# A change to a kernel

A Trainium2 kernel in Tile. Each change is traced through the code before it is run; then its result is given, and at the end why.

## The inputs

From the reference program:

~~~python
D_MODEL = 1024
BATCH = 1
SEQ = 1024
DEPTH = 1
EXPAND = 2
D_MIX = EXPAND * D_MODEL
HEAD_DIM = 64
D_SSD = D_MIX // 2
D_SB = D_MIX - D_SSD
N_SSD_HEADS = D_SSD // HEAD_DIM
N_SB_HEADS = D_SB // HEAD_DIM
SSD_GROUPS = 2
SSD_STATE = 128
CONV_WIDTH = 4
D_CONV = D_SSD + 2 * SSD_GROUPS * SSD_STATE
SSD_CHUNK = 128
SB_BLOCK = 128
D_FF = -(-8 * D_MODEL // (3 * 256)) * 256
N_MOD = 6
EPS = 1e-6
IN_SPLITS = [int(s) for s in np.cumsum([D_SSD, D_CONV, N_SSD_HEADS, D_SB, D_SB])]
D_IN_PROJ = IN_SPLITS[-1] + D_SB
kernel_name = "hymba_ssd_stickbreaking_adaln_block"
_drawn_inputs = setup_inputs
def setup_inputs(seed: int = 0) -> dict:
    key = jax.random.key(seed)
    ks = jax.random.split(key, 24)
    f32 = jnp.float32
    nrm = lambda k, shape, s: jax.random.normal(k, shape, f32) * s
    dt0 = jnp.exp(jax.random.uniform(ks[8], (DEPTH, N_SSD_HEADS), f32,
                                     float(np.log(1e-3)), float(np.log(1e-1))))
    dt_bias = dt0 + jnp.log(-jnp.expm1(-dt0))
    return {
        "x": nrm(ks[0], (BATCH, SEQ, D_MODEL), 1.0),
        "c": nrm(ks[1], (BATCH, D_MODEL), 1.0),
        "w_ada": nrm(ks[2], (DEPTH, D_MODEL, N_MOD * D_MODEL), 0.5 * D_MODEL ** -0.5),
        "b_ada": nrm(ks[3], (DEPTH, N_MOD * D_MODEL), 0.01),
        "norm1_w": 1.0 + nrm(ks[4], (DEPTH, D_MODEL), 0.02),
        "w_in": nrm(ks[5], (DEPTH, D_MODEL, D_IN_PROJ), D_MODEL ** -0.5),
        "conv_w": nrm(ks[6], (DEPTH, CONV_WIDTH, D_CONV), CONV_WIDTH ** -0.5),
        "conv_b": nrm(ks[7], (DEPTH, D_CONV), 0.01),
        "dt_bias": dt_bias,
        "a_log": jnp.log(jax.random.uniform(ks[9], (DEPTH, N_SSD_HEADS), f32, 1.0, 16.0)),
        "d_skip": 1.0 + nrm(ks[10], (DEPTH, N_SSD_HEADS), 0.02),
        "ssd_norm_w": 1.0 + nrm(ks[11], (DEPTH, D_SSD), 0.02),
        "q_norm_w": 1.0 + nrm(ks[12], (DEPTH, HEAD_DIM), 0.02),
        "k_norm_w": 1.0 + nrm(ks[13], (DEPTH, HEAD_DIM), 0.02),
        "w_out": nrm(ks[14], (DEPTH, D_MIX, D_MODEL), D_MIX ** -0.5),
        "norm2_w": 1.0 + nrm(ks[15], (DEPTH, D_MODEL), 0.02),
        "w_gate": nrm(ks[16], (DEPTH, D_MODEL, D_FF), D_MODEL ** -0.5),
        "w_up": nrm(ks[17], (DEPTH, D_MODEL, D_FF), D_MODEL ** -0.5),
        "w_down": nrm(ks[18], (DEPTH, D_FF, D_MODEL), D_FF ** -0.5),
    }
def setup_inputs(seed=0):
    import zlib
    import numpy as np
    out = dict(_drawn_inputs(seed))
    spreads = {}
    factors = {'b_ada': 4.602,
     'norm1_w': 8.0,
     'conv_b': 47.218,
     'd_skip': 64.0,
     'ssd_norm_w': 24.376,
     'q_norm_w': 8.0,
     'k_norm_w': 8.0,
     'norm2_w': 8.0}
    for name, (base, spread) in spreads.items():
        noise = np.random.default_rng([zlib.crc32(name.encode()), seed]).standard_normal(out[name].shape)
        drawn = base * np.exp(spread * noise) if base else spread * noise
        out[name] = __import__('jax').numpy.asarray(drawn.astype(out[name].dtype))
    for name, factor in factors.items():
        out[name] = (out[name] * factor).astype(out[name].dtype)
    return out
~~~

## The kernel

This version passes the check below. Parts that the changes do not touch are left out, as marked.

~~~python
from contextlib import ExitStack
import concourse.bass as bass
import concourse.tile as tile
from concourse import mybir
from concourse.masks import make_identity
F32 = mybir.dt.float32
F32R = mybir.dt.float32r
I32 = mybir.dt.int32
AF = mybir.ActivationFunctionType
ALU = mybir.AluOpType
PSUM = bass.MemoryType.PSUM
DRAM = bass.MemoryType.DRAM
P = 128
S = 1024
D = 1024
KT = D // P
TB = S // P
H = 16
HD = 64
# ... lines 20 to 24 left out
def build(tc, t, dbg=None, stop=None):
    nc = tc.nc
    dbg = dbg or {}
    dma = nc.sync.dma_start
    st = ExitStack()
    def mm(out, lhsT, rhs, start, stop):
        nc.tensor.matmul(out, lhsT, rhs, start=start, stop=stop)
    def mm3(out, sh, sl, mh, ml, start, stop):
        mm(out, sh, mh, start, False)
        mm(out, sh, ml, False, False)
        mm(out, sl, mh, False, stop)
    def f32(ap):
        return ap.bitcast(F32)
    def lo_of(lo, src, hi):
        nc.vector.tensor_tensor(out=lo, in0=src, in1=f32(hi), op=ALU.subtract)
    x_d = t["x"][0]
    w_ada = t["w_ada"][0]
    w_in = t["w_in"][0]
    w_out = t["w_out"][0]
    w_gate, w_up, w_down = t["w_gate"][0], t["w_up"][0], t["w_down"][0]
    def kview(w, c0, n):
        return w[:, c0:c0 + n].rearrange("(k p) c -> p k c", p=P)
    const = st.enter_context(tc.tile_pool(name="const", bufs=1))
# ... lines 48 to 56 stand in the diff
    nc.gpsimd.memset(ones, 1.0)
    tri = const.tile([P, P], F32, name="tri")
    nc.gpsimd.affine_select(out=tri, in_=ones, compare_op=ALU.is_ge, fill=0.0, base=0,
                            pattern=[[1, P]], channel_multiplier=-1)
    sfx = const.tile([P, P], F32, name="sfx")
    nc.gpsimd.affine_select(out=sfx, in_=ones, compare_op=ALU.is_ge, fill=0.0, base=-1,
                            pattern=[[-1, P]], channel_multiplier=1)
    cols0 = const.tile([P, 80], F32, name="cols0")
    cols1 = const.tile([P, 62], F32, name="cols1")
    badaT = cols0[:, 8:56]
    n1T, n2T, ssdnT = cols0[:, 56:64], cols0[:, 64:72], cols0[:, 72:80]
    convw, convb = cols1[:, 0:48], cols1[:, 48:60]
    qnw, knw = cols1[:, 60:61], cols1[:, 61:62]
    cond = const.tile([P, KT], F32, name="cond")
    modT = const.tile([P, 32], F32, name="modT")
    sc2 = const.tile([P, KT], F32, name="sc2")
    sh2 = modT[:, 8:16]
    tiny = st.enter_context(tc.tile_pool(name="tiny", bufs=2))
    def rsqrt(n, src, scale, tag):
        v = tiny.tile([P, n], F32, tag=tag + "v", name="rs_v")
        y = tiny.tile([P, n], F32, tag=tag + "y", name="rs_y")
        u = tiny.tile([P, n], F32, tag=tag + "u", name="rs_u")
        nc.vector.tensor_scalar(out=v, in0=src, scalar1=scale, scalar2=EPS, op0=ALU.mult, op1=ALU.add)
        nc.vector.tensor_scalar(out=y.bitcast(I32), in0=v.bitcast(I32), scalar1=-0.5,
                                scalar2=RSQRT_MAGIC, op0=ALU.mult, op1=ALU.add)
        for _ in range(3):
            nc.vector.tensor_tensor(out=u, in0=y, in1=y, op=ALU.mult)
            nc.vector.scalar_tensor_tensor(out=u, in0=u, scalar=-0.5, in1=v, op0=ALU.mult, op1=ALU.mult)
            nc.vector.scalar_tensor_tensor(out=y, in0=u, scalar=1.5, in1=y, op0=ALU.add, op1=ALU.mult)
        return y
    apool = st.enter_context(tc.tile_pool(name="apool", bufs=16))
    def page(name):
        return apool.tile([P, S], F32R, tag="page", name=name)
    hh = [page(f"hh{k}") for k in range(KT)]
    hl = [page(f"hl{k}") for k in range(KT)]
    xw = ExitStack()
    xwp = xw.enter_context(tc.tile_pool(name="xwp", bufs=3))
    psx = xw.enter_context(tc.tile_pool(name="psx", bufs=4, space=PSUM))
    xw_tiles = {}
    def load_x_weights(g, b):
        fb = [4 * g, 4 * g + 1, 4 * g + 2, 4 * g + 3, 8 + g, 10 + g][b]
        c0 = D + fb * P
        raw = xwp.tile([P, KT, P], F32, tag="xraw", bufs=2, name="xraw")
        hi = xwp.tile([P, KT, P], F32R, tag="xhi", name="xhi")
        lo = xwp.tile([P, KT, P], F32R, tag="xlo", name="xlo")
        dma(out=raw, in_=kview(w_in, c0, P))
        for k2 in range(0, KT, 4):
            s = slice(k2, k2 + 4)
            nc.scalar.copy(hi[:, s], raw[:, s])
            lo_of(lo[:, s], raw[:, s], hi[:, s])
        xw_tiles[g, b] = (hi, lo, fb)
    with tc.tile_pool(name="start", bufs=1) as sp, tc.tile_pool(name="ps0", bufs=1, space=PSUM) as ps0:
        rows0 = sp.tile([80, P], F32, name="rows0")
        dma(out=rows0[0:8, :], in_=t["c"][0].rearrange("(r p) -> r p", p=P))
        dma(out=rows0[8:56, :], in_=t["b_ada"][0].rearrange("(r p) -> r p", p=P))
        dma(out=rows0[56:64, :], in_=t["norm1_w"][0].rearrange("(r p) -> r p", p=P))
        dma(out=rows0[64:72, :], in_=t["norm2_w"][0].rearrange("(r p) -> r p", p=P))
        dma(out=rows0[72:80, :], in_=t["ssd_norm_w"][0].rearrange("(r p) -> r p", p=P))
# ... lines 115 to 127 left out
        dma(out=rows1[0:48, :], in_=t["conv_w"][0].rearrange("j (r p) -> (j r) p", p=P))
        dma(out=rows1[48:60, :], in_=t["conv_b"][0].rearrange("(r p) -> r p", p=P))
# ... lines 130 to 132 left out
        for rows, n, cols in ((rows0, 80, cols0), (rows1, 62, cols1)):
            pt = ps0.tile([P, 512], F32, tag="tr", bufs=2, name="pt")
            nc.tensor.transpose(out=pt[:, :n], in_=rows, identity=ident[:n, :n])
            nc.vector.tensor_copy(cols, pt[:, :n])
        nc.vector.tensor_scalar(out=qnw, in0=qnw, scalar1=HD ** -0.5, scalar2=None, op0=ALU.mult)
        nc.scalar.activation(cond, cols0[:, 0:8], AF.Sigmoid)
        nc.vector.tensor_tensor(out=cond, in0=cond, in1=cols0[:, 0:8], op=ALU.mult)
        ssq = sp.tile([P, TB], F32, name="ssq")
        for i in range(0, TB, 2):
            for ii in (i, i + 1):
                junk = sp.tile([P, D], F32, tag="junk", name="junk")
                nc.scalar.activation(junk, xt[ii], AF.Square, accum_out=ssq[:, ii:ii + 1])
            r = rsqrt(2, ssq[:, i:i + 2], 1.0 / D, "n1")
            for ii in (i, i + 1):
# ... lines 147 to 161 stand in the diff
            nc.vector.scalar_tensor_tensor(out=scc, in0=pc[:, 2:4], scalar=1.0,
                                           in1=badaT[:, 8 + 2 * j:10 + 2 * j], op0=ALU.add, op1=ALU.add)
            nc.vector.tensor_tensor(out=scc, in0=scc, in1=n1T[:, 2 * j:2 * j + 2], op=ALU.mult)
            for kk in range(2):
                k = 2 * j + kk
                for half in range(2):
                    pt = ps0.tile([P, 512], F32, tag="tr", bufs=2, name="pt")
                    for i in range(4):
                        nc.tensor.transpose(out=pt[:, i * P:(i + 1) * P],
                                            in_=xt[4 * half + i][:, k * P:(k + 1) * P], identity=ident)
# ... lines 172 to 178 stand in the diff
            dma(out=dbg["hT"][0, k], in_=f32(hh[k]))
            dma(out=dbg["hT"][1, k], in_=f32(hl[k]))
    if stop == "hT":
        xw.close(); st.close(); return
    def x_matmuls(g, bs):
        res = {}
        for b in bs:
            for half in range(2):
                res[b, half] = psx.tile([P, 512], F32, tag="px", name="px")
        def one(b, half, k):
            hi, lo, _ = xw_tiles[g, b]
            s = slice(half * 512, half * 512 + 512)
# ... lines 191 to 201 left out
    def x_block(g, bs):
        res = x_matmuls(g, bs)
        for b in bs:
            fb = xw_tiles[g, b][2]
            u = xwp.tile([P, S + 3], F32, tag="xu", bufs=2, name="xu")
            nc.gpsimd.memset(u[:, 0:3], 0.0)
            for half in range(2):
                nc.scalar.copy(u[:, 3 + 512 * half:515 + 512 * half], res[b, half])
            v = xwp.tile([P, S], F32, tag="xv", bufs=2, name="xv")
            nc.gpsimd.tensor_scalar(out=v, in0=u[:, 0:S], scalar1=convw[:, fb:fb + 1],
                                    scalar2=convb[:, fb:fb + 1], op0=ALU.mult, op1=ALU.add)
            for j in range(1, 4):
                nc.vector.scalar_tensor_tensor(out=v, in0=u[:, j:j + S], scalar=convw[:, 12 * j + fb:12 * j + fb + 1],
                                               in1=v, op0=ALU.mult, op1=ALU.add)
            sg = xwp.tile([P, S], F32, tag="xsg", bufs=1, name="xsg")
            nc.scalar.activation(sg, v, AF.Sigmoid)
# ... lines 218 to 260 stand in the diff
    dtw = dtt.tile([P, KT, H], F32, name="dtw")
    dma(out=dtw, in_=kview(w_in, 2560, H))
    dtw2 = dtt.tile([P, KT, 2 * H], F32R, name="dtw2")
    nc.scalar.copy(dtw2[:, :, 0:H], dtw)
    lo_of(dtw2[:, :, H:], dtw, dtw2[:, :, 0:H])
    dtu = dtt.tile([2 * H, S], F32, name="dtu")
    for half in range(2):
        s = slice(half * 512, half * 512 + 512)
        pu = ps("pu")
        for k in range(KT):
            mm(pu[0:2 * H, :], dtw2[:, k], hh[k][:, s], k == 0, False)
# ... lines 272 to 280 left out
        dma(out=bc16[:, i], in_=t[n].broadcast_to([P, H]))
# ... lines 282 to 285 left out
        nc.scalar.activation(a, x, AF.Sigmoid, scale=-1.0)
# ... lines 287 to 315 left out
    mm(pcs[:, CH:2 * CH], sfx, adt, True, True)
    mm(pcs[:, 2 * CH:3 * CH], ones, adt, True, True)
    cs = dtp.tile([P, CH], F32, name="cs")
    nc.vector.tensor_copy(cs, pcs[:, 0:CH])
    ex3 = dtp.tile([P, 3 * CH], F32, name="ex3")
    pos_exp(ex3, pcs[:, 0:3 * CH], 3 * CH, "x")
    ecs, edec, etot = ex3[:, 0:CH], ex3[:, CH:2 * CH], ex3[:, 2 * CH:]
    ptc = ps("ptc")
    nc.tensor.transpose(out=ptc[:, 0:CH], in_=cs, identity=ident)
    csT = dtt.tile([P, CH], F32, name="csT")
    nc.scalar.copy(csT, ptc[:, 0:CH])
# ... lines 327 to 333 stand in the diff
        for k in range(KT):
            raw = zp.tile([P, 512], F32, tag="zraw", bufs=3, name="zraw")
            w = zp.tile([P, 2, 512], F32R, tag="zw", bufs=8, name="zw")
            dma(out=raw, in_=w_in[k * P:(k + 1) * P, g * 512:(g + 1) * 512])
            nc.scalar.copy(w[:, 0], raw)
            lo_of(w[:, 1], raw, w[:, 0])
            res.append(w)
        return res
    def h8(ap):
        return ap.rearrange("p (h d) -> p h d", d=HD)
    def hb(col):
        return col.unsqueeze(2).to_broadcast([P, 8, HD])
    def ssd_group(g):
        zw = load_z_weights(g)
        prev = None
        for c in range(TB):
            tok = slice(c * P, (c + 1) * P)
            hc = slice(c * H + g * 8, c * H + g * 8 + 8)
            xc = sq.tile([P, 6, P], F32, tag="xc", bufs=2, name="xc")
            dma(out=xc, in_=xbc_s[g, :, :, tok].rearrange("b p t -> p b t"))
            BT, CT = xc[:, 4], xc[:, 5]
            pt = ps("pt")
            nc.tensor.transpose(out=pt[:, 0:P], in_=BT, identity=ident)
            mm(pt[:, P:2 * P], BT, CT, True, True)
            btok = sq.tile([P, P], F32, tag="btok", name="btok")
            nc.scalar.copy(btok, pt[:, 0:P])
            scT = sq.tile([P, P], F32, tag="scT", name="scT")
            nc.vector.tensor_tensor(out=scT, in0=pt[:, P:2 * P], in1=tri, op=ALU.mult)
            px = ps("px_t")
            for i in range(4):
# ... lines 364 to 370 stand in the diff
            if prev is not None:
                pyo = ps("pyo")
                mm(pyo, CT, prev, True, True)
                yo = sq.tile([P, 512], F32, tag="yo", bufs=1, name="yo")
                nc.vector.tensor_tensor(out=h8(yo), in0=h8(pyo), in1=hb(ecs[:, hc]), op=ALU.mult)
                nc.vector.tensor_tensor(out=yy, in0=yy, in1=yo, op=ALU.add)
            if c + 1 < TB:
                pst = ps("pst")
                mm(pst, btok, xdd, True, True)
                new = sq.tile([P, 512], F32, tag="state", name="state")
                if prev is None:
                    nc.scalar.copy(new, pst)
                else:
                    nc.vector.tensor_tensor(out=h8(new), in0=h8(prev), in1=hb(etot[:, hc]), op=ALU.mult)
                    nc.vector.tensor_tensor(out=new, in0=new, in1=pst, op=ALU.add)
                prev = new
            pyd = ps("pyd")
            for q in range(2):
                seg = sq.tile([P, 4, P], F32, tag="seg", bufs=3, name="seg")
                r0 = (c * H + g * 8 + q * 4) * P
# ... lines 391 to 399 stand in the diff
                    mm(pyd[:, hs], seg[:, i], xdt[:, hs], True, True)
            nc.vector.tensor_tensor(out=yy, in0=yy, in1=pyd, op=ALU.add)
            pz = psx.tile([P, 512], F32, tag="px", name="pz")
            for k in range(KT):
                mm3(pz, hh[k][:, tok], hl[k][:, tok], zw[k][:, 0], zw[k][:, 1], k == 0, k == KT - 1)
            sz = sq.tile([P, 512], F32, tag="sz", bufs=2, name="sz")
# ... lines 406 to 421 stand in the diff
        x_block(1, (b,))
    ssd_group(1)
    if "yssd" in dbg:
        dma(out=dbg["yssd"], in_=yssd_s)
        dma(out=dbg["dt"], in_=dtv)
    ssd.close()
    xw.close()
# ... lines 429 to 467 stand in the diff
                pp = psp.tile([P, 512], F32, tag="pp", name="pp")
# ... lines 469 to 504 stand in the diff
        a = (n // 2 + P - 1) // P * P
        return [(a, n), (0, a)]
    def attention(p):
        for hd in range(2):
            kp = kp_t[p, hd]
            for i in range(4):
                ws = []
                for qb in (2 * i, 2 * i + 1):
                    n = (qb + 1) * P
                    big = "b" if n > 512 else "s"
                    be = ap2.tile([P, 1024 if big == "b" else 512], F32, tag="be" + big, name="be")
                    pr = ap2.tile([P, 1028 if big == "b" else 516], F32, tag="pr" + big, name="pr")
                    nc.gpsimd.memset(pr[:, n:n + 1], 0.0)
                    qc = slice((qb & 1) * P, (qb & 1) * P + P)
                    for c0, c1 in chunks(n):
                        pl = psl.tile([P, 512], F32, tag="pl", name="pl")
                        mm(pl[:, 0:c1 - c0], qs_t[p, i][:, hd, 0, qc], kp[:, c0:c1], True, False)
                        mm(pl[:, 0:c1 - c0], qs_t[p, i][:, hd, 1, qc], kp[:, c0:c1], False, True)
                        nc.scalar.activation(pr[:, c0:c1], pl[:, 0:c1 - c0], AF.Sigmoid, scale=-1.0)
                        nc.scalar.activation(be[:, c0:c1], pl[:, 0:c1 - c0], AF.Sigmoid)
                    rev = pr[:, 0:n][:, ::-1]
                    nc.vector.tensor_tensor_scan(out=rev, data0=rev, data1=idz[:, S - n:][:, ::-1], initial=0.0,
                                                 op0=ALU.mult, op1=ALU.max)
                    nc.vector.tensor_tensor(out=be[:, 0:n], in0=be[:, 0:n], in1=pr[:, 1:n + 1], op=ALU.mult)
                    ws.append(be)
                wts = []
                for jp in range(i + 1):
                    pt = pst_.tile([P, 512], F32, tag="pt", name="ptw")
                    for j2 in range(2):
                        js = slice((2 * jp + j2) * P, (2 * jp + j2 + 1) * P)
                        if jp < i or j2 == 0:
                            nc.tensor.transpose(out=pt[:, j2 * 256:j2 * 256 + P], in_=ws[0][:, js], identity=ident)
                            nc.tensor.transpose(out=pt[:, j2 * 256 + P:j2 * 256 + 256], in_=ws[1][:, js], identity=ident)
# ... lines 538 to 541 left out
                    wl = ap2.tile([P, 512], F32R, tag="wtl", bufs=4, name="wtl")
                    nc.scalar.copy(wh[:, 0:m], pt[:, 0:m])
                    lo_of(wl[:, 0:m], pt[:, 0:m], wh[:, 0:m])
                    wts.append((wh, wl))
                pa = psa.tile([P, 512], F32, tag="pa", name="pa")
                for j in range(2 * i + 2):
                    sv = v_t[p, j // 2][:, j & 1, hd]
                    wh, wl = wts[j // 2]
                    if j < 2 * i + 1:
                        o, c = pa[:, 0:256], slice((j & 1) * 256, (j & 1) * 256 + 256)
                    else:
# ... lines 553 to 651 stand in the diff
    dma(out=g2b, in_=mod_rows[:, 3 * D:4 * D].broadcast_to([P, D]))
    a_t = {}
    def gate_up(f):
        hi = fp2.tile([P, KT, 2, P], F32R, tag="ghi", name="ghi")
        lo = fp2.tile([P, KT, 2, P], F32R, tag="glo", name="glo")
        for k4 in range(0, KT, 4):
            raw = fp2.tile([P, 4, 2, P], F32, tag="graw", bufs=2, name="graw")
            s = slice(k4, k4 + 4)
            dma(out=raw[:, :, 0], in_=kview(w_gate, f * P, P)[:, s])
            dma(out=raw[:, :, 1], in_=kview(w_up, f * P, P)[:, s])
            nc.scalar.copy(hi[:, s], raw)
            lo_of(lo[:, s], raw, hi[:, s])
        for half in range(2):
            s = slice(half * 512, half * 512 + 512)
            pg = psg.tile([P, 512], F32, tag="gu", name="pg")
# ... lines 667 to 679 left out
    def down(fs, last):
        for ct in range(2):
            cs_ = slice(ct * 512, ct * 512 + 512)
# ... lines 683 to 691 left out
            for i in range(TB):
                po = pso.tile([P, 512], F32, tag="po", name="pdn")
# ... lines 694 to 724 left out
~~~

## The check

Each version is built for the chip and then run in the instruction-level simulator with its race detector on. The run must end, and the outputs must be finite and agree with the reference within bounds. A version can fail by a data race, a semaphore race, a deadlock, NaN or inf, wrong values, a read of memory that it has not written, or a refusal by the build. The simulator fills memory that was never written with NaN and refuses most reads of bytes that still belong to an earlier tile. Tile gives a tile its slot at its first write; tiles of one tag take their slots in the order in which the code first writes them, while other ready work may be reordered; a deadlock over slots is found when the kernel is built. The race detector takes semaphore waits and drains, with what follows from them, as order. Queue order serves between TensorE's matmuls and transposes, except in the row-tile case below; on another engine it does not order a compute instruction's write after an earlier compute instruction's read, whatever the distance. It also counts as data races, when nothing orders them, two engines on one PSUM bank and 32-partition quadrant, reads included; two matmuls from different row tiles of one tiling mode into one bank and quadrant; and two Pool instructions in which different Q7 cores both read or both write the same 16 partitions, the cores being counted from each operand's start partition. A wait on an engine's compute instruction covers its earlier compute instructions. Most reads of SBUF or PSUM bytes last written under another tensor's name are refused, padding included.

## Change 1, to the kernel above

~~~diff
--- before.py
+++ after.py
@@ -48,9 +48,9 @@
     dram = st.enter_context(tc.tile_pool(name="dram", bufs=1, space=DRAM))
     xbc_s = dram.tile([NG, 6, P, S], F32, name="xbc_s")
     csT_s = dram.tile([P, P], F32, name="csT_s")
-    yssd_s = dram.tile([D, S], F32, name="yssd_s")
+    yssd_s = dram.tile([TB, P, KT, P], F32, name="yssd_s")
     mod_s = dram.tile([32, P], F32, name="mod_s")
-    ysb_s = dram.tile([D, S], F32, name="ysb_s")
+    ysb_s = dram.tile([TB, 2, 2, HD, KT, P], F32, name="ysb_s")
     ident = const.tile([P, P], F32, name="ident")
     make_identity(nc, ident)
     ones = const.tile([P, P], F32, name="ones")
@@ -147,15 +147,20 @@
                 nc.vector.tensor_scalar(out=xt[ii], in0=xt[ii], scalar1=r[:, ii - i:ii - i + 1],
                                         scalar2=None, op0=ALU.mult)
         for j in range(4):
-            acc = sp.tile([P, 512], F32, tag="acc", bufs=2, name="acc")
             raw = ada_raw[j].rearrange("p k a b -> p k (a b)")
-            nc.vector.tensor_scalar(out=acc, in0=raw[:, 0], scalar1=cond[:, 0:1], scalar2=None, op0=ALU.mult)
-            for k in range(1, KT):
-                nc.vector.scalar_tensor_tensor(out=acc, in0=raw[:, k], scalar=cond[:, k:k + 1], in1=acc,
-                                               op0=ALU.mult, op1=ALU.add)
             pc = ps0.tile([P, 4], F32, tag="pc", bufs=2, name="pc")
-            for i in range(4):
-                mm(pc[:, i:i + 1], acc[:, i * P:(i + 1) * P], ones[:, 0:1], True, True)
+            if j < 2:
+                for i in range(4):
+                    for k in range(KT):
+                        mm(pc[:, i:i + 1], raw[:, k, i * P:(i + 1) * P], cond[:, k:k + 1], k == 0, k == KT - 1)
+            else:
+                acc = sp.tile([P, 512], F32, tag="acc", bufs=2, name="acc")
+                nc.vector.tensor_scalar(out=acc, in0=raw[:, 0], scalar1=cond[:, 0:1], scalar2=None, op0=ALU.mult)
+                for k in range(1, KT):
+                    nc.vector.scalar_tensor_tensor(out=acc, in0=raw[:, k], scalar=cond[:, k:k + 1], in1=acc,
+                                                   op0=ALU.mult, op1=ALU.add)
+                for i in range(4):
+                    mm(pc[:, i:i + 1], acc[:, i * P:(i + 1) * P], ones[:, 0:1], True, True)
             shc = sp.tile([P, 2], F32, tag="shc", bufs=4, name="shc")
             scc = sp.tile([P, 2], F32, tag="scc", bufs=4, name="scc")
             nc.vector.tensor_tensor(out=shc, in0=pc[:, 0:2], in1=badaT[:, 2 * j:2 * j + 2], op=ALU.add)
@@ -172,7 +177,7 @@
                     s = slice(half * 512, half * 512 + 512)
                     hf = sp.tile([P, 512], F32, tag="hf", bufs=3, name="hf")
                     nc.scalar.activation(hf, pt, AF.Identity, scale=scc[:, kk:kk + 1], bias=shc[:, kk:kk + 1])
-                    nc.vector.tensor_copy(hh[k][:, s], hf)
+                    nc.scalar.copy(hh[k][:, s], hf)
                     lo_of(hl[k][:, s], hf, hh[k][:, s])
     if "hT" in dbg:
         for k in range(KT):
@@ -218,43 +223,12 @@
             nc.vector.tensor_tensor(out=v, in0=v, in1=sg, op=ALU.mult)
             dma(out=xbc_s[g, b], in_=v)
     x_block(0, (4, 5))
-    for b in range(4):
-        load_x_weights(0, b)
-        x_block(0, (b,))
-    if "xbc" in dbg:
-        for b in (4, 5, 0, 1, 2, 3):
-            load_x_weights(1, b)
-            x_block(1, (b,))
-        dma(out=dbg["xbc"], in_=xbc_s)
-    if stop == "xbc":
-        xw.close(); st.close(); return
-    with tc.tile_pool(name="adap", bufs=1) as adp, tc.tile_pool(name="psad", bufs=1, space=PSUM) as psad:
-        for j in range(8):
-            c0 = 2 * D + 512 * j
-            acc = adp.tile([P, 512], F32, tag="acc", bufs=2, name="acc")
-            for k in range(KT):
-                raw = adp.tile([P, 512], F32, tag="raw", bufs=8, name="adaraw")
-                dma(out=raw, in_=w_ada[k * P:(k + 1) * P, c0:c0 + 512])
-                if k == 0:
-                    nc.vector.tensor_scalar(out=acc, in0=raw, scalar1=cond[:, 0:1], scalar2=None, op0=ALU.mult)
-                else:
-                    nc.vector.scalar_tensor_tensor(out=acc, in0=raw, scalar=cond[:, k:k + 1], in1=acc,
-                                                   op0=ALU.mult, op1=ALU.add)
-            pc = psad.tile([P, 4], F32, tag="pc", bufs=2, name="pc")
-            for i in range(4):
-                mm(pc[:, i:i + 1], acc[:, i * P:(i + 1) * P], ones[:, 0:1], True, True)
-            nc.vector.tensor_tensor(out=modT[:, 4 * j:4 * j + 4], in0=pc, in1=badaT[:, 16 + 4 * j:20 + 4 * j], op=ALU.add)
-        nc.vector.scalar_tensor_tensor(out=sc2, in0=modT[:, 16:24], scalar=1.0, in1=n2T, op0=ALU.add, op1=ALU.mult)
-        pg = psad.tile([P, P], F32, tag="pg", name="pgt")
-        nc.tensor.transpose(out=pg[0:32, :], in_=modT, identity=ident)
-        gT = adp.tile([32, P], F32, name="gT")
-        nc.vector.tensor_copy(gT, pg[0:32, :])
-        dma(out=mod_s, in_=gT)
     ssd = ExitStack()
+    zp = ssd.enter_context(tc.tile_pool(name="zp", bufs=1))
     dtp = ssd.enter_context(tc.tile_pool(name="dtp", bufs=1))
     dtx = ExitStack()
     dtt = dtx.enter_context(tc.tile_pool(name="dtt", bufs=1))
-    pss = ssd.enter_context(tc.tile_pool(name="pss", bufs=4, space=PSUM))
+    pss = ssd.enter_context(tc.tile_pool(name="pss", bufs=4, space=PSUM, reuse_waits="tile"))
     CH = TB * H
     def ps(name):
         return pss.tile([P, 512], F32, tag="ps", name=name)
@@ -327,7 +301,38 @@
     dma(out=csT_s, in_=csT)
     csT_rows = csT_s.rearrange("(o r) l -> o (r l)", o=1)
     dtx.close()
-    zp = ssd.enter_context(tc.tile_pool(name="zp", bufs=1))
+    for b in range(4):
+        load_x_weights(0, b)
+        x_block(0, (b,))
+    if "xbc" in dbg:
+        for b in (4, 5, 0, 1, 2, 3):
+            load_x_weights(1, b)
+            x_block(1, (b,))
+        dma(out=dbg["xbc"], in_=xbc_s)
+    if stop == "xbc":
+        xw.close(); st.close(); return
+    with tc.tile_pool(name="adap", bufs=1, reuse_waits="tile") as adp:
+        for j in range(8):
+            c0 = 2 * D + 512 * j
+            acc = adp.tile([P, 512], F32, tag="acc", bufs=2, name="acc")
+            for k in range(KT):
+                raw = adp.tile([P, 512], F32, tag="raw", bufs=8, name="adaraw")
+                dma(out=raw, in_=w_ada[k * P:(k + 1) * P, c0:c0 + 512])
+                if k == 0:
+                    nc.vector.tensor_scalar(out=acc, in0=raw, scalar1=cond[:, 0:1], scalar2=None, op0=ALU.mult)
+                else:
+                    nc.vector.scalar_tensor_tensor(out=acc, in0=raw, scalar=cond[:, k:k + 1], in1=acc,
+                                                   op0=ALU.mult, op1=ALU.add)
+            pc = ps("pc_")[:, 0:4]
+            for i in range(4):
+                mm(pc[:, i:i + 1], acc[:, i * P:(i + 1) * P], ones[:, 0:1], True, True)
+            nc.vector.tensor_tensor(out=modT[:, 4 * j:4 * j + 4], in0=pc, in1=badaT[:, 16 + 4 * j:20 + 4 * j], op=ALU.add)
+        nc.vector.scalar_tensor_tensor(out=sc2, in0=modT[:, 16:24], scalar=1.0, in1=n2T, op0=ALU.add, op1=ALU.mult)
+        pg = ps("pgt")[:, 0:P]
+        nc.tensor.transpose(out=pg[0:32, :], in_=modT, identity=ident)
+        gT = adp.tile([32, P], F32, name="gT")
+        nc.vector.tensor_copy(gT, pg[0:32, :])
+        dma(out=mod_s, in_=gT)
     sq = ssd.enter_context(tc.tile_pool(name="sq", bufs=2, reuse_waits="tile"))
     def load_z_weights(g):
         res = []
@@ -364,7 +369,7 @@
                 nc.tensor.transpose(out=px[:, i * P:(i + 1) * P], in_=xc[:, i], identity=ident)
             xdt = sq.tile([P, 512], F32, tag="xdt", name="xdt")
             nc.vector.tensor_tensor(out=h8(xdt), in0=h8(px), in1=hb(dtv[:, hc]), op=ALU.mult)
-            yy = sq.tile([P, 512], F32, tag="yy", name="yy")
+            yy = sq.tile([P, 512], F32, tag="yy", bufs=4, name="yy")
             nc.vector.tensor_tensor(out=h8(yy), in0=h8(px), in1=hb(dskip[:, g * 8:g * 8 + 8]), op=ALU.mult)
             xdd = sq.tile([P, 512], F32, tag="xdd", bufs=1, name="xdd")
             nc.vector.tensor_tensor(out=h8(xdd), in0=h8(xdt), in1=hb(edec[:, hc]), op=ALU.mult)
@@ -391,9 +396,8 @@
                 dma(out=seg.rearrange("p h l -> p (h l)"), in_=csT_rows[:, r0:r0 + 4 * P].broadcast_to([P, 4 * P]))
                 for i in range(4):
                     col = c * H + g * 8 + q * 4 + i
-                    nc.vector.tensor_scalar(out=seg[:, i], in0=seg[:, i], scalar1=cs[:, col:col + 1],
-                                            scalar2=0.0, op0=ALU.subtract, op1=ALU.min)
-                nc.scalar.activation(seg, seg, AF.Exp)
+                    nc.scalar.activation(seg[:, i], seg[:, i], AF.Relu, scale=-1.0, bias=cs[:, col:col + 1])
+                nc.scalar.activation(seg, seg, AF.Exp, scale=-1.0)
                 nc.vector.tensor_tensor(out=seg, in0=seg, in1=scT.unsqueeze(1).to_broadcast([P, 4, P]), op=ALU.mult)
                 for i in range(4):
                     hs = slice((q * 4 + i) * HD, (q * 4 + i + 1) * HD)
@@ -406,16 +410,23 @@
             nc.scalar.activation(sz, pz, AF.Sigmoid)
             nc.vector.tensor_tensor(out=sz, in0=sz, in1=pz, op=ALU.mult)
             nc.vector.tensor_tensor(out=yy, in0=yy, in1=sz, op=ALU.mult)
-            ssq = tiny.tile([P, 1], F32, tag="yssq", name="yssq")
-            nc.scalar.activation(sz, yy, AF.Square, accum_out=ssq)
-            r = rsqrt(1, ssq, 1.0 / 512, "yn")
-            nc.vector.tensor_scalar(out=yy, in0=yy, scalar1=r, scalar2=None, op0=ALU.mult)
-            pyt = ps("pyt")
-            for i in range(4):
-                nc.tensor.transpose(out=pyt[:, i * P:(i + 1) * P], in_=yy[:, i * P:(i + 1) * P], identity=ident)
-            yt = sq.tile([P, 4, P], F32, tag="yt", bufs=2, name="yt")
-            nc.scalar.copy(yt.rearrange("p a b -> p (a b)"), pyt)
-            dma(out=yssd_s.rearrange("(b p) t -> p b t", p=P)[:, 4 * g:4 * g + 4, tok], in_=yt)
+            if c % 2 == 0:
+                ssq = tiny.tile([P, 2], F32, tag="yssq", name="yssq")
+                ys = []
+            nc.scalar.activation(sz, yy, AF.Square, accum_out=ssq[:, c % 2:c % 2 + 1])
+            ys.append(yy)
+            if c % 2 == 0:
+                continue
+            r = rsqrt(2, ssq, 1.0 / 512, "yn")
+            for cc in range(2):
+                y = ys[cc]
+                nc.scalar.activation(y, y, AF.Copy, scale=r[:, cc:cc + 1])
+                pyt = ps("pyt")
+                for i in range(4):
+                    nc.tensor.transpose(out=pyt[:, i * P:(i + 1) * P], in_=y[:, i * P:(i + 1) * P], identity=ident)
+                yt = sq.tile([P, 4, P], F32, tag="yt", bufs=2, name="yt")
+                nc.scalar.copy(yt.rearrange("p a b -> p (a b)"), pyt)
+                dma(out=yssd_s[c - 1 + cc, :, 4 * g:4 * g + 4], in_=yt)
     ssd_group(0)
     for b in (4, 5, 0, 1, 2, 3):
         load_x_weights(1, b)
@@ -429,39 +440,41 @@
     if stop == "yssd":
         st.close(); return
     at = ExitStack()
-    ap1 = at.enter_context(tc.tile_pool(name="ap1", bufs=1, reuse_waits="tile"))
-    ap2 = at.enter_context(tc.tile_pool(name="ap2", bufs=2, reuse_waits="tile"))
-    psp = at.enter_context(tc.tile_pool(name="psp", bufs=2, space=PSUM, reuse_waits="tile"))
-    psl = at.enter_context(tc.tile_pool(name="psl", bufs=2, space=PSUM, reuse_waits="tile"))
-    pst_ = at.enter_context(tc.tile_pool(name="pst", bufs=2, space=PSUM, reuse_waits="tile"))
-    psq = at.enter_context(tc.tile_pool(name="psq", bufs=1, space=PSUM, reuse_waits="tile"))
-    psa = at.enter_context(tc.tile_pool(name="psa", bufs=1, space=PSUM, reuse_waits="tile"))
+    def apool_(name, bufs=1, **kw):
+        return at.enter_context(tc.tile_pool(name=name, bufs=bufs, reuse_waits="tile", **kw))
+    apw, apq, ap1, ap2 = apool_("apw"), apool_("apq"), apool_("ap1"), apool_("ap2")
+    psp = apool_("psp", 2, space=PSUM)
+    psq = apool_("psq", 1, space=PSUM)
+    psl = apool_("psl", 2, space=PSUM)
+    pst_ = apool_("pst", 2, space=PSUM)
+    psa = apool_("psa", 1, space=PSUM)
     NP = H // 2
     NQS = 5
+    qs_tiles = [apq.tile([P, 2, 2, 256], F32R, name=f"qs{i}") for i in range(NQS)]
+    for q in qs_tiles:
+        nc.gpsimd.memset(f32(q)[64:128, 0, 1], 0.0)
+        nc.gpsimd.memset(f32(q)[0:64, 1, 1], 0.0)
     idz = ap1.tile([P, S], F32, name="idz")
     nc.gpsimd.memset(idz[:, 0:S - P], 0.0)
     nc.gpsimd.tensor_copy(idz[:, S - P:], ident)
-    qs_tiles = [ap1.tile([P, 2, 2, 256], F32R, name=f"qs{i}") for i in range(NQS)]
-    for q in qs_tiles:
-        nc.gpsimd.memset(f32(q)[64:128, 0, 1], 0.0)
-        nc.gpsimd.memset(f32(q)[0:64, 1, 1], 0.0)
     w_pages, kp_t, qs_t, v_t = {}, {}, {}, {}
     def qkv_weights(p):
         for k in range(KT):
-            raw = ap2.tile([P, 3, P], F32, tag="wraw", bufs=3, name="wraw")
-            w = ap2.tile([P, 2, 3 * P], F32R, tag="wp", bufs=10, name="wp")
+            raw = apw.tile([P, 3, P], F32, tag="wraw", bufs=3, name="wraw")
+            w = apw.tile([P, 2, 3 * P], F32R, tag="wp", bufs=10, name="wp")
             src = w_in[k * P:(k + 1) * P, 2576:5648].rearrange("p (a c) -> p a c", c=D)[:, :, p * P:(p + 1) * P]
             dma(out=raw, in_=src)
             rf = raw.rearrange("p a c -> p (a c)")
-            nc.scalar.copy(w[:, 0], rf)
+            nc.gpsimd.tensor_scalar(out=w[:, 0], in0=rf, scalar1=1.0, scalar2=0.0, op0=ALU.mult, op1=ALU.add)
             lo_of(w[:, 1], rf, w[:, 0])
             w_pages[p, k] = w
-    def qkv(p):
+    def qkv(p, early):
+        hp = (lambda: tc.high_priority(offset=early)) if early else ExitStack
         for hd in range(2):
-            kp_t[p, hd] = ap2.tile([P, S], F32R, tag="kp", bufs=4, name="kp")
+            kp_t[p, hd] = apq.tile([P, S], F32R, tag="kp", bufs=4, name="kp")
         for u in range(4):
-            raw = ap2.tile([P, 2, 256], F32, tag="qkraw", name="qkraw")
-            vt = ap2.tile([P, 2, 2, P], F32R, tag="vt", bufs=5, name="vt")
+            raw = apq.tile([P, 2, 384], F32, tag="qkraw", bufs=3, name="qkraw")
+            vt = apq.tile([P, 2, 2, P], F32R, tag="vt", bufs=5, name="vt")
             v_t[p, u] = vt
             for t2 in range(2):
                 tok = slice((2 * u + t2) * P, (2 * u + t2 + 1) * P)
@@ -469,36 +482,45 @@
                 for k in range(KT):
                     w = w_pages[p, k]
                     mm3(pp[:, 0:384], hh[k][:, tok], hl[k][:, tok], w[:, 0], w[:, 1], k == 0, k == KT - 1)
-                nc.scalar.copy(raw[:, t2], pp[:, 0:256])
-                pv = pp[:, 256:384].rearrange("p (h d) -> p h d", d=HD)
-                nc.scalar.copy(vt[:, t2, :, 0:HD], pv)
-                nc.vector.tensor_tensor(out=vt[:, t2, :, HD:], in0=pv, in1=f32(vt)[:, t2, :, 0:HD], op=ALU.subtract)
-            r8 = raw.rearrange("p t (a d) -> p (t a) d", d=HD)
-            sqv = ap2.tile([P, 8, HD], F32, tag="sqv", bufs=1, name="sqv")
-            nc.scalar.activation(sqv, r8, AF.Square)
-            red = tiny.tile([P, 8], F32, tag="qkred", name="qkred")
-            nc.vector.tensor_reduce(out=red, in_=sqv, op=ALU.add, axis=mybir.AxisListType.X)
-            r = rsqrt(8, red, 1.0 / HD, "qk")
-            nc.vector.tensor_tensor(out=r8, in0=r8, in1=r.unsqueeze(2).to_broadcast([P, 8, HD]), op=ALU.mult)
+                with hp():
+                    nc.scalar.copy(raw[:, t2], pp[:, 0:384])
+            with hp():
+                rv = raw[:, :, 256:384].rearrange("p t (h d) -> p t h d", d=HD)
+                for t2 in range(2):
+                    nc.gpsimd.tensor_scalar(out=vt[:, t2, :, 0:HD], in0=rv[:, t2], scalar1=1.0, scalar2=0.0,
+                                            op0=ALU.mult, op1=ALU.add)
+                    nc.vector.tensor_tensor(out=vt[:, t2, :, HD:], in0=rv[:, t2], in1=f32(vt)[:, t2, :, 0:HD],
+                                            op=ALU.subtract)
+                r4 = raw[:, :, 0:256].rearrange("p t (a d) -> p t a d", d=HD)
+                sqv = apq.tile([P, 2, 4, HD], F32, tag="sqv", bufs=1, name="sqv")
+                nc.scalar.activation(sqv.rearrange("p t a d -> p t (a d)"), raw[:, :, 0:256], AF.Square)
+                red = tiny.tile([P, 8], F32, tag="qkred", name="qkred")
+                nc.vector.tensor_reduce(out=red, in_=sqv.rearrange("p t a d -> p (t a) d"), op=ALU.add,
+                                        axis=mybir.AxisListType.X)
+                r = rsqrt(8, red, 1.0 / HD, "qk").rearrange("p (t a) -> p t a", a=4)
+                for t2 in range(2):
+                    nc.vector.tensor_tensor(out=r4[:, t2], in0=r4[:, t2],
+                                            in1=r[:, t2].unsqueeze(2).to_broadcast([P, 4, HD]), op=ALU.mult)
             pq = psq.tile([P, 512], F32, tag="pq", name="pq")
-            for i in range(2):
-                for t2 in range(2):
-                    nc.tensor.transpose(out=pq[:, (2 * i + t2) * P:(2 * i + t2 + 1) * P],
-                                        in_=raw[:, t2, i * P:(i + 1) * P], identity=ident)
             qs = qs_tiles[(4 * p + u) % NQS]
             qs_t[p, u] = qs
             tok = slice(u * 256, u * 256 + 256)
-            for hd in range(2):
-                own = slice(hd * HD, hd * HD + HD)
-                oth = slice(HD - hd * HD, 2 * HD - hd * HD)
-                kp = kp_t[p, hd]
-                nc.scalar.activation(qs[own, hd, 0], pq[own, 0:256], AF.Copy, scale=qnw[own])
-                nc.scalar.activation(kp[own, tok], pq[own, 256:512], AF.Copy, scale=knw[own])
-                nc.scalar.activation(qs[oth, hd, 0], pq[own, 0:256], AF.Copy, scale=qnw[own])
-                nc.vector.scalar_tensor_tensor(out=qs[own, hd, 1], in0=pq[own, 0:256], scalar=qnw[own],
-                                               in1=f32(qs)[own, hd, 0], op0=ALU.mult, op1=ALU.subtract)
-                nc.vector.scalar_tensor_tensor(out=kp[oth, tok], in0=pq[own, 256:512], scalar=knw[own],
-                                               in1=f32(kp)[own, tok], op0=ALU.mult, op1=ALU.subtract)
+            with hp():
+                for i in range(2):
+                    for t2 in range(2):
+                        nc.tensor.transpose(out=pq[:, (2 * i + t2) * P:(2 * i + t2 + 1) * P],
+                                            in_=raw[:, t2, i * P:(i + 1) * P], identity=ident)
+                for hd in range(2):
+                    own = slice(hd * HD, hd * HD + HD)
+                    oth = slice(HD - hd * HD, 2 * HD - hd * HD)
+                    kp = kp_t[p, hd]
+                    nc.scalar.activation(qs[own, hd, 0], pq[own, 0:256], AF.Copy, scale=qnw[own])
+                    nc.scalar.activation(kp[own, tok], pq[own, 256:512], AF.Copy, scale=knw[own])
+                    nc.scalar.activation(qs[oth, hd, 0], pq[own, 0:256], AF.Copy, scale=qnw[own])
+                    nc.vector.scalar_tensor_tensor(out=qs[own, hd, 1], in0=pq[own, 0:256], scalar=qnw[own],
+                                                   in1=f32(qs)[own, hd, 0], op0=ALU.mult, op1=ALU.subtract)
+                    nc.vector.scalar_tensor_tensor(out=kp[oth, tok], in0=pq[own, 256:512], scalar=knw[own],
+                                                   in1=f32(kp)[own, tok], op0=ALU.mult, op1=ALU.subtract)
     def chunks(n):
         if n <= 512:
             return [(0, n)]
@@ -553,99 +575,101 @@
                         o, c = pa[:, P:256], slice(256, 384)
                     mm(o, sv, wh[:, c], j == 0, False)
                     mm(o, sv, wl[:, c], False, j == 2 * i + 1)
-                yt = ap2.tile([HD, 256], F32, tag="yth", name="yth")
-                y2 = ap2.tile([HD, 256], F32, tag="yt2", name="yt2")
-                nc.scalar.copy(yt, pa[HD:P, 0:256])
-                nc.vector.tensor_tensor(out=y2, in0=pa[0:HD, 0:256], in1=yt, op=ALU.add)
-                dma(out=ysb_s[(2 * p + hd) * HD:(2 * p + hd + 1) * HD, i * 256:(i + 1) * 256], in_=y2)
+                yt = ap2.tile([P, 2, P], F32, tag="yth", bufs=3, name="yth")
+                nc.scalar.copy(yt.rearrange("p a b -> p (a b)"), pa[:, 0:256])
+                dma(out=ysb_s[2 * i:2 * i + 2, hd].rearrange("t v d k c -> (v d) t k c")[:, :, p], in_=yt)
     qkv_weights(0)
-    qkv(0)
+    qkv(0, 0)
     for p in range(NP):
         if p + 1 < NP:
             qkv_weights(p + 1)
+        p0 = tc.cur_priority
         attention(p)
         if p + 1 < NP:
-            qkv(p + 1)
+            qkv(p + 1, tc.cur_priority - p0)
     if "ysb" in dbg:
         dma(out=dbg["ysb"], in_=ysb_s)
     at.close()
     if stop == "ysb":
         st.close(); return
-    x1p = st.enter_context(tc.tile_pool(name="x1p", bufs=1, reuse_waits="tile"))
     psg = st.enter_context(tc.tile_pool(name="psg", bufs=4, space=PSUM, reuse_waits="tile"))
     pso = st.enter_context(tc.tile_pool(name="pso", bufs=2, space=PSUM, reuse_waits="tile"))
     psr = st.enter_context(tc.tile_pool(name="psr", bufs=2, space=PSUM, reuse_waits="tile"))
+    x1p = st.enter_context(tc.tile_pool(name="x1p", bufs=1, side="right", reuse_waits="tile"))
     ou = ExitStack()
     opp = ou.enter_context(tc.tile_pool(name="opp", bufs=2, reuse_waits="tile"))
     mod_rows = mod_s.rearrange("(o r) p -> o (r p)", o=1)
     x1 = [x1p.tile([P, D], F32, name=f"x1_{i}") for i in range(TB)]
+    g1b = opp.tile([P, D], F32, bufs=1, name="g1b")
+    def out_weights(part, tiles):
+        res = {}
+        for ct in range(2):
+            for k in range(KT):
+                raw = opp.tile([P, 512], F32, tag="oraw", bufs=2, name="oraw")
+                w = tiles(f"ow{part}{ct}{k}")
+                dma(out=raw, in_=w_out[part * D + k * P:part * D + (k + 1) * P, ct * 512:ct * 512 + 512])
+                if part == 0:
+                    nc.scalar.activation(w[:, 0:512], raw, AF.Copy, scale=ssdnT[:, k:k + 1])
+                    nc.vector.scalar_tensor_tensor(out=w[:, 512:], in0=raw, scalar=ssdnT[:, k:k + 1],
+                                                   in1=f32(w)[:, 0:512], op0=ALU.mult, op1=ALU.subtract)
+                else:
+                    nc.scalar.copy(w[:, 0:512], raw)
+                    lo_of(w[:, 512:], raw, w[:, 0:512])
+                res[ct, k] = w
+        return res
+    def out_part(part, i, w):
+        raw = opp.tile([P, KT, P], F32, tag="yraw", bufs=1, name="yraw")
+        hi = opp.tile([P, KT, P], F32R, tag="yhi", name="yhi")
+        lo = opp.tile([P, KT, P], F32R, tag="ylo", name="ylo")
+        if part == 0:
+            dma(out=raw, in_=yssd_s[i])
+            nc.scalar.copy(hi, raw)
+            lo_of(lo, raw, hi)
+        else:
+            for hd in range(2):
+                dma(out=raw[hd * HD:hd * HD + HD], in_=ysb_s[i, hd, 0])
+            rb = opp.tile([P, KT, P], F32, tag="hn", bufs=1, name="rb")
+            for hd in range(2):
+                dma(out=rb[hd * HD:hd * HD + HD], in_=ysb_s[i, hd, 1])
+            nc.vector.tensor_tensor(out=raw, in0=raw, in1=rb, op=ALU.add)
+            nc.scalar.copy(hi, raw)
+            lo_of(lo, raw, hi)
+        for ct in range(2):
+            cs_ = slice(ct * 512, ct * 512 + 512)
+            po = pso.tile([P, 512], F32, tag="po", name="po")
+            for k in range(KT):
+                mm3(po, hi[:, k], lo[:, k], w[ct, k][:, 0:512], w[ct, k][:, 512:], k == 0, k == KT - 1)
+            tmp = opp.tile([P, 512], F32, tag="otmp", bufs=1, name="otmp")
+            nc.vector.tensor_tensor(out=tmp, in0=po, in1=g1b[:, cs_], op=ALU.mult)
+            nc.vector.tensor_tensor(out=x1[i][:, cs_], in0=x1[i][:, cs_], in1=tmp, op=ALU.add)
+    wa = out_weights(0, page)
+    dma(out=g1b, in_=mod_rows[:, 0:D].broadcast_to([P, D]))
     for i in range(TB):
         dma(out=x1[i], in_=x_d[i * P:(i + 1) * P, :])
-    g1b = opp.tile([P, D], F32, bufs=1, name="g1b")
-    dma(out=g1b, in_=mod_rows[:, 0:D].broadcast_to([P, D]))
-    def load_y(src, pages):
-        hi, lo = pages
-        for k in range(KT):
-            for half in range(2):
-                s = slice(half * 512, half * 512 + 512)
-                raw = opp.tile([P, 512], F32, tag="oraw", bufs=3, name="yraw")
-                dma(out=raw, in_=src[k * P:(k + 1) * P, s])
-                nc.scalar.copy(hi[k][:, s], raw)
-                lo_of(lo[k][:, s], raw, hi[k][:, s])
-    def out_part(part, hi, lo):
-        for ct in range(2):
-            cs_ = slice(ct * 512, ct * 512 + 512)
-            wp = []
-            for k in range(KT):
-                raw = opp.tile([P, 512], F32, tag="oraw", bufs=3, name="oraw")
-                w = opp.tile([P, 2, 512], F32R, tag="ow", bufs=8, name="ow")
-                dma(out=raw, in_=w_out[part * D + k * P:part * D + (k + 1) * P, cs_])
-                if part == 0:
-                    nc.scalar.activation(w[:, 0], raw, AF.Copy, scale=ssdnT[:, k:k + 1])
-                    nc.vector.scalar_tensor_tensor(out=w[:, 1], in0=raw, scalar=ssdnT[:, k:k + 1], in1=f32(w)[:, 0],
-                                                   op0=ALU.mult, op1=ALU.subtract)
-                else:
-                    nc.scalar.copy(w[:, 0], raw)
-                    lo_of(w[:, 1], raw, w[:, 0])
-                wp.append(w)
-            for i in range(TB):
-                po = pso.tile([P, 512], F32, tag="po", name="po")
-                tok = slice(i * P, (i + 1) * P)
-                for k in range(KT):
-                    mm3(po, hi[k][:, tok], lo[k][:, tok], wp[k][:, 0], wp[k][:, 1], k == 0, k == KT - 1)
-                tmp = opp.tile([P, 512], F32, tag="otmp", bufs=1, name="otmp")
-                nc.vector.tensor_tensor(out=tmp, in0=po, in1=g1b[:, cs_], op=ALU.mult)
-                nc.vector.tensor_tensor(out=x1[i][:, cs_], in0=x1[i][:, cs_], in1=tmp, op=ALU.add)
-    ya = ([page(f"yah{k}") for k in range(KT)], [page(f"yal{k}") for k in range(KT)])
-    load_y(yssd_s, ya)
-    out_part(0, *ya)
-    yb = tuple([opp.tile([P, S], F32R, bufs=1, name=f"yb{v}{k}") for k in range(KT)] for v in "hl")
-    load_y(ysb_s, yb)
-    out_part(1, *yb)
-    ou.close()
-    ff = ExitStack()
-    fp = ff.enter_context(tc.tile_pool(name="fp", bufs=2, reuse_waits="tile"))
+    for i in range(TB):
+        out_part(0, i, wa)
+    wb = out_weights(1, lambda n: opp.tile([P, S], F32R, bufs=1, name=n))
     h2h = [page(f"h2h{k}") for k in range(KT)]
     h2l = [page(f"h2l{k}") for k in range(KT)]
-    for half in range(2):
-        hn = []
-        for i in range(4 * half, 4 * half + 4):
-            h = fp.tile([P, D], F32, tag="hn", bufs=4, name="hn")
-            ssq = tiny.tile([P, 1], F32, tag="n2ssq", name="n2ssq")
-            nc.scalar.activation(h, x1[i], AF.Square, accum_out=ssq)
-            r = rsqrt(1, ssq, 1.0 / D, "n2")
-            nc.vector.tensor_scalar(out=h, in0=x1[i], scalar1=r, scalar2=None, op0=ALU.mult)
-            hn.append(h)
-        s = slice(half * 512, half * 512 + 512)
-        for k in range(KT):
+    for i in range(TB):
+        out_part(1, i, wb)
+        tok = slice(i * P, (i + 1) * P)
+        h = opp.tile([P, D], F32, tag="hn", bufs=1, name="hn")
+        ssq = tiny.tile([P, 1], F32, tag="n2ssq", name="n2ssq")
+        nc.scalar.activation(h, x1[i], AF.Square, accum_out=ssq)
+        r = rsqrt(1, ssq, 1.0 / D, "n2")
+        nc.vector.tensor_scalar(out=h, in0=x1[i], scalar1=r, scalar2=None, op0=ALU.mult)
+        for k4 in range(0, KT, 4):
             pt = psr.tile([P, 512], F32, tag="pr", name="pt2")
-            for i in range(4):
-                nc.tensor.transpose(out=pt[:, i * P:(i + 1) * P], in_=hn[i][:, k * P:(k + 1) * P], identity=ident)
-            hf = fp.tile([P, 512], F32, tag="hf2", bufs=2, name="hf2")
-            nc.scalar.activation(hf, pt, AF.Identity, scale=sc2[:, k:k + 1], bias=sh2[:, k:k + 1])
-            nc.vector.tensor_copy(h2h[k][:, s], hf)
-            lo_of(h2l[k][:, s], hf, h2h[k][:, s])
-    ff.close()
+            for k in range(k4, k4 + 4):
+                nc.tensor.transpose(out=pt[:, (k - k4) * P:(k - k4 + 1) * P], in_=h[:, k * P:(k + 1) * P], identity=ident)
+            for k in range(k4, k4 + 4):
+                hf = opp.tile([P, P], F32, tag="hf2", bufs=3, name="hf2")
+                nc.scalar.activation(hf, pt[:, (k - k4) * P:(k - k4 + 1) * P], AF.Identity, scale=sc2[:, k:k + 1],
+                                     bias=sh2[:, k:k + 1])
+                nc.vector.tensor_copy(h2h[k][:, tok], hf)
+                lo_of(h2l[k][:, tok], hf, h2h[k][:, tok])
+    ou.close()
     ff2 = ExitStack()
     fp2 = ff2.enter_context(tc.tile_pool(name="fp2", bufs=2, reuse_waits="tile"))
     g2b = fp2.tile([P, D], F32, bufs=1, name="g2b")
~~~

### Trace

**1. Hunks in order.**
- DRAM: `yssd_s` becomes [8,128,8,128] and `ysb_s` [8,2,2,64,8,128].
- Modulation: j<2 sums over k on TensorE into `pc`.
- `hh` copy moves from VectorE to ScalarE.
- The x blocks 0..3 and the `adap` section move after the dt section. `psad` goes, and `pc`/`pg` come from `pss`. `zp` opens earlier, and `pss` gains `reuse_waits="tile"`.
- `yy` gets 4 slots. The decay uses Relu/Exp on ScalarE. The norm is done per pair of chunks.
- Attention: new pools, `qkraw` [P,2,384]×3, GpSimd copies, priority offsets, `yth` [P,2,P]×3.
- Tail: `x1p` on the right side, `out_part` per token tile, norm2 folded in, tag `hn` shared by `rb` and `h`.

**2. Modulation.** `mm(pc[:, i:i+1], raw[:, k, ...], cond[:, k:k+1], k == 0, k == KT - 1)` gives raw.T @ cond, [128,1], summed over k=0..7, which equals the old acc-then-ones sum. Does a later start damage column 0? Group i=0 ends at k=7 before i=1 starts. As the Trainium skill's PSUM page states, a first matmul clears written bits, not data, so column 0's finished sum stays. Then k=1..7 of column 1 find their bit set and add. The dtype of `ada_raw` stands in lines left out. `cond` is complete before the loop.

**3. Order of dt, x blocks, adap.** PSUM: `psx` 4 + `pss` 4 = 8 banks. `ps0` is closed, and the three `psad` banks are gone. The dt section reads `hh`/`hl` and constants, not `xbc_s`, in its printed lines. `modT` and `sc2` are first needed after `adap` (`g1b`, norm2). `pc = ps("pc_")[:, 0:4]` has its four columns written before `in0=pc` reads them. `pg[0:32, :]` is written and read in the same rows. `csT` leaves by DMA from `dtt`, whose region `adap` reuses; that wait is Tile's release of `csT`. Pools close last-in first-out: dtt, adap, then sq/dtp/zp, then xw.

**4. Space in the SSD phase, bytes per partition.** const 2816 (4×512+320+256+32+128+32); tiny 15 tags×2×32=960; apool 65536; xwp 8192+12288+12288+8256+8192+4096=53312; zp 6144+32768=38912; sq 6144+1024+1024+4096+8192+2048+2048+4096+6144+4096+4096=43008. Sum 204544. Against about 208 KiB (224−16), about 8,300 remain for `dtp`. Its seen tiles (`cs` 512, `ex3` 1536, `dtv`) are under 3 KiB; part of that pool's list is left out. It appears to fit.

**5. Decay.** Old: exp(min(seg−cs,0)). New: Relu(−seg+cs), then Exp(−that), which is exp(−max(cs−seg,0)), the same. Overflow is impossible because the exponent is never positive. The four in-place Relus and the whole-tile Exp are write-then-read on one engine, so Tile's dependency tracking must supply the wait.

**6. Paired norm.** c=0: `ssq` column 0, ys=[yy0], continue. c=1: column 1, then rsqrt over both columns, scale, transpose, DMA to tiles 0 and 1. Middle c=5: tiles 4 and 5. Last c=7: 6 and 7. The `continue` skips nothing else, since `prev = new` stands earlier. Four `yy` slots hold two pairs. Could the in-place `activation(y, y, AF.Copy, ...)` write before the Square's read of y ends? It needs `r`, which VectorE computes after waiting on both Squares through `ssq`, so both reads precede it.

**7. Scratch layouts.** yssd: tile c, partition p, block 4g+i holds channel (4g+i)·128+p; `raw <- yssd_s[i]` gives raw[p,k,t], matching weight row k·128+p. Both groups fill all eight blocks. ysb: `pa` rows 0–63 are the high part of v, 64–127 the low. `"t v d k c -> (v d) t k c"[:, :, p]` is [128,2,128], like `yt`. The read puts head hd at partitions 64hd.. and block k=p, so the channel is 128p+64hd+d, as `w_out` expects. v=0 plus v=1 is the old `y2` sum, done by VectorE on two operands starting at partition 0.

**8. qkv.** `raw[:, t2]` takes all 384 columns from PSUM by ScalarE, so GpSimd reads only SBUF. `rv[:, t2]` is [P,2,64], like its output. Both new Pool ops start at partition 0 on 128 partitions, so core k keeps the same 16 partitions. Square goes [P,2,256] to `sqv`; the reduce gives [P,8] ordered t·4+a; `r` viewed (t,a) matches `r4[:, t2]`. VectorE's write to columns 0:256 follows the Square through `red`; GpSimd reads columns 256:384, so no overlap. Rounding on the Pool write into F32R feeds `lo_of` or, for `vt`, the same subtraction, which subtracts whatever was stored.

**9. Can the priority offset close a cycle?** For p+1, u=0: `vt` uses the fifth slot, qs index (4p+4)%5 was last used by (p−1,3), and `kp` uses the two slots of p−1. For u=1, `vt` waits for `v_t[p,0]`, released after attention(p)'s last matmul that reads it. Attention(p) takes slots in `ap2`, `psl`, `pst`, `psa`, none held by qkv(p+1). Per tag, first writes follow code order, and in code order every slot is released before its next taker: wp 8 of 10, kp 4, vt 4 of 5, pq 1. No cycle is seen.

**10. Space in attention.** apw 4608+30720=35328; apq 20480+16384+9216+10240+2048=58368; idz 4096; ap2: be 12288, pr 8256+4160, wtl 8192, wth 8192 if also four, yth 3072, sum 44160. Total 141952, plus 69312 below = 211264, about 1,500 under about 212,800. It fits on this count; `wth`'s slot count is in lines left out.

**11. Tail.** x1p 32768; opp: oraw 4096, g1b 4096, yraw 4096, yhi and ylo 16384, hn 4096, otmp 2048, ow1 65536, hf2 1536 = 101888. With 69312: 203968, which fits. Pages: 16 `wa` tiles wait for hh/hl, done after qkv(7). The 16 h2 pages wait for out_part(0,7), which needs nothing from them. `hn`, one slot: `rb` is filled by two half DMAs and read by the add before `h` is written; the next `rb` waits for `h`'s transposes. `raw` likewise is filled in both 64-row halves. PSUM is 4+2+2 banks. All eight i write `h2h[k][:, tok]`, covering 1024 columns before `gate_up`.

**12. Weighing.** No fault is found. The riskiest item is the attention SBUF total, closed by the 211264 count with a thin margin. The riskiest new access is the in-place scaling of y, closed by `r = rsqrt(2, ssq, ...)`. The forecast is a pass, with a refusal for space the likeliest alternative.

Verdict before the run: it passes the check (chance of passing: 75 in 100).

### Result

The version deadlocked.

~~~text
DeadlockException: Deadlock detected!
Tile pr_4194 (needed by I-4195, InstMemset from kernel.py::539) is waiting for a slot of tag 'prs' of pool 'ap2' (bufs=1); all of that tag's slots are held by pr_3998.
Tile be_3997 (needed by I-4004, InstActivation from kernel.py::546) is waiting for a slot of tag 'bes' of pool 'ap2' (bufs=1); all of that tag's slots are held by be_3987.
Tile pl_4059 (needed by I-4060, InstMatmult from kernel.py::31) is waiting for a slot of tag 'pl' (without tag= or offset=, a tile's tag is its name) of pool 'psl' (bufs=2); all of that tag's slots are held by pl_4000, pl_4054.
Tile pr_4109 (needed by I-4110, InstMemset from kernel.py::539) is waiting for a slot of tag 'prb' of pool 'ap2' (bufs=1); all of that tag's slots are held by pr_4052.
Tile ptw_4066 (needed by I-4067, InstMatmult from kernel.py::558) is waiting for a slot of tag 'pt' of pool 'pst' (bufs=2); all of that tag's slots are held by ptw_4007, ptw_4016.
Tile be_4051 (needed by I-4058, InstActivation from kernel.py::546) is waiting for a slot of tag 'beb' of pool 'ap2' (bufs=1); all of that tag's slots are held by be_4036.
Tile vt_4531 (needed by I-4584, InstTensorScalarPtr from kernel.py::490) is waiting for a slot of tag 'vt' (without tag= or offset=, a tile's tag is its name) of pool 'apq' (bufs=5); all of that tag's slots are held by vt_3540, vt_3633, vt_3726, vt_3819, vt_4438.
Tile pq_4701 (needed by I-4702, InstMatmult from kernel.py::511) is waiting for a slot of tag 'pq' (without tag= or offset=, a tile's tag is its name) of pool 'psq' (bufs=1); all of that tag's slots are held by pq_4608.
Tile qkraw_5335 (needed by I-5362, InstTensorCopy from kernel.py::486) is waiting for a slot of tag 'qkraw' (without tag= or offset=, a tile's tag is its name) of pool 'apq' (bufs=3); all of that tag's slots are held by qkraw_4530, qkraw_4623, qkraw_4716.
[cut]
~~~

## Trying a fix

The message gives `ap2` `bufs=1`: `be_3997` waits for tag `bes`, held by `be_3987`. `attention` keeps two `be` tiles in `ws`; they share a tag for every `i`. The numbers fit `i = 1`: `be_3987` is `ws[0]`, `be_3997` `ws[1]`. Within one `ptw` the first transpose of `ws[1]` precedes the second of `ws[0]`, so `be_3987` likely cannot be released before `be_3997` is written. `pr_3998` and `pl_4000` belong to `be_3997`; `be_4036` and `be_4051` are the same pair for `i = 2`. The `vt`, `pq` and `qkraw` lines are `qkv(1)` and later, behind attention; the rest is cut. `apool_("ap2")` set it off: the old pool had `bufs=2`. Step 10 counted two slots. Restoring two at the pool mends `be` and `pr` together.

~~~diff
--- before.py
+++ after.py
@@ -443,5 +443,5 @@
     def apool_(name, bufs=1, **kw):
         return at.enter_context(tc.tile_pool(name=name, bufs=bufs, reuse_waits="tile", **kw))
-    apw, apq, ap1, ap2 = apool_("apw"), apool_("apq"), apool_("ap1"), apool_("ap2")
+    apw, apq, ap1, ap2 = apool_("apw"), apool_("apq"), apool_("ap1"), apool_("ap2", 2)
     psp = apool_("psp", 2, space=PSUM)
     psq = apool_("psq", 1, space=PSUM)
~~~

Both `be` tiles of a pair get a slot, so the transposes can finish and release them, and `qkv(1)` follows. The other printed tags in `ap2` set their own count. Step 10's 211264 bytes already include two slots for `be` and `pr`, about 1,500 under about 212,800, with `wth` likely at four. The thin margin and faults that the build never reached, in the tail or in the priority offsets, remain the risk; a pass is likelier. Chance of passing: 83 in 100.

The patched version passed the check.

The run confirms that two slots for each tag of `ap2` that names no count of its own clear the deadlock; the patched version was not run on a chip. The patch cures the fault and gives up nothing the change set out to do. Two slots for `pr` were not tested apart from `be`; in code order the last reader of each `pr`, the product into `be`, comes before the next `pr` is written, so the `pr` lines of the message follow from the shortage of `be`. The forecast guessed `wth` at four slots from left-out lines. `if stop == "xbc":` now returns with `ssd` open, and should close it first.

## Why change 1 failed

A tile gives up its slot only after all its readers, which follows from the language's release of a tile after all its accessors. A tag that names no count takes its pool's. At i = 2 the shortage is certain: `ws[0]` is read into three `ptw` tiles, `pt` has two slots, and freeing one needs `ws[1]`. Before the change, the two slots of the pool's default protected these lines.

On a chip. The build stops while the instructions are being ordered, so no program exists and nothing reaches a chip.

The trace in hindsight. Step 9 went wrong. It claimed "in code order every slot is released before its next taker", then counted `wp`, `kp`, `vt` and `pq`, but not `be` or `pr`. `ws` keeps the first `be` alive while the second is written, so with one slot the claim is false.

Step 10 shows why this was missed: its "be 12288, pr 8256+4160" are two-slot figures, though the diff prints `def apool_(name, bufs=1, **kw)` and `apool_("ap2")`. With one slot they are 6144 and 6208, so `ap2` falls from 44160 to 31808 and the total from 211264 to 198912, on the step's own assumption of four `wth` slots. The thin margin that step 12 called the riskiest item belongs to the patched version, not to the one that was traced.

Reading the default, then running i = 2 by hand with one `beb` slot and two `pt` slots, would have shown the cycle. Step 9's account of `vt` waiting for attention(p) was sound.

To carry over. When pool openings move into a helper with a default, compare each pool's slot count before and after, and for every tag without its own `bufs` count the tiles that are live at once, each from its first write to its last read or write, whether a Python list keeps them or a later line simply reads or writes them.
